# A change to a kernel

A Trainium2 kernel in raw Bass. Each change is traced through the code before it is run; then its result is given, and at the end why.

## The inputs

From the reference program:

~~~python
D_MODEL = 1024
BATCH = 1
SEQ = 128
DEPTH = 1
DEC_BATCH = 1
DEC_SEQ = 512
PAST_LEN = 128
GRID_W = 64
Q_BLOCK = 128
ROPE_THETA = 10000.0
LN_EPS = 1e-5
A_HEADS = 8
A_HEAD_DIM = 64
A_V_DIM = 2 * A_HEAD_DIM
B_HEADS = 16
B_KV_HEADS = 4
B_HEAD_DIM = 64
A_QK_W = A_HEADS * 2 * A_HEAD_DIM
A_V_W = A_HEADS * A_V_DIM
B_Q_W = B_HEADS * B_HEAD_DIM
B_KV_W = B_KV_HEADS * B_HEAD_DIM
IN_SPLITS = (A_QK_W, A_QK_W, A_V_W, B_Q_W, B_KV_W, B_KV_W, D_MODEL, D_MODEL)
IN_W = sum(IN_SPLITS)
IN_OFFSETS = [sum(IN_SPLITS[:i + 1]) for i in range(len(IN_SPLITS) - 1)]
N_GROUPS = 4
EXPERTS_PER_GROUP = 4
N_EXPERTS = N_GROUPS * EXPERTS_PER_GROUP
TOP_K_FINE = 2
EXPERT_FF = 512
DEEPNORM_ALPHA = (2 * DEPTH) ** 0.25
DEEPNORM_BETA = (8 * DEPTH) ** -0.25
kernel_name = "hybrid_diffattn_gqa_hiermoe_prefix_ctx_step"
~~~

The reference program's inputs, by name, type and shape:

~~~text
x_prompt: float32 [1, 128, 1024]
x_sample: float32 [1, 512, 1024]
cache_a_k: float32 [1, 1, 128, 8, 2, 64]
cache_a_v: float32 [1, 1, 128, 8, 128]
cache_b_k: float32 [1, 1, 128, 4, 64]
cache_b_v: float32 [1, 1, 128, 4, 64]
c: float32 [1, 1024]
c_ctx: float32 [1024]
w_ada: float32 [1, 1024, 6144]
b_ada: float32 [1, 6144]
w_in: float32 [1, 1024, 6656]
lambda_q1: float32 [1, 64]
lambda_k1: float32 [1, 64]
lambda_q2: float32 [1, 64]
lambda_k2: float32 [1, 64]
a_subln_g: float32 [1, 128]
b_q_g: float32 [1, 64]
b_k_g: float32 [1, 64]
w_br_a: float32 [1, 1024, 1024]
w_br_b: float32 [1, 1024, 1024]
w_o: float32 [1, 1024, 1024]
ln1_g: float32 [1, 1024]
ln1_b: float32 [1, 1024]
w_coarse: float32 [1, 1024, 4]
b_coarse: float32 [1, 4]
w_fine: float32 [1, 1024, 16]
b_fine: float32 [1, 16]
w_gate_up: float32 [1, 16, 1024, 1024]
w_down: float32 [1, 16, 512, 1024]
ln2_g: float32 [1, 1024]
ln2_b: float32 [1, 1024]
~~~

## The kernel

This version passes the check below. Parts that the changes do not touch are left out, as marked.

~~~python
import math
from contextlib import ExitStack
import numpy as np
import concourse.bass as bass
from concourse import mybir
F32 = mybir.dt.float32
F32R = mybir.dt.float32r
I32 = mybir.dt.int32
U32 = mybir.dt.uint32
ACT = mybir.ActivationFunctionType
ALU = mybir.AluOpType
AX = mybir.AxisListType
P = 128
D = 1024
KD = D // P
N_LAT = 512
N_CTX = 128
TL = N_LAT // P
NT = TL + 1
PROMPT = TL
GRID_W = 64
HD = 64
# ... lines 23 to 26 left out
NE = 16
# ... lines 28 to 32 left out
ALPHA = 2 ** 0.25
SCALE = HD ** -0.5
LAMBDA_INIT = 0.8 - 0.6 * math.exp(0.0)
CW = 512
# ... lines 37 to 45 left out
OVER = (PAIRS - NE) // P
TILES = NE + OVER
MORE = TILES - NE
# ... lines 49 to 54 stand in the diff
    for _ in range(3):
        link(dve.tensor_tensor(half, y, y, ALU.mult))
        link(dve.scalar_tensor_tensor(half, half, -0.5, v, ALU.mult, ALU.mult))
        link(dve.scalar_tensor_tensor(y, half, 1.5, y, ALU.add, ALU.mult))
def rsqrt_column(dve, link, y, v, t, shifted):
    link(dve.tensor_scalar(shifted, v.bitcast(I32), 1, None, ALU.logical_shift_right))
# ... lines 61 to 66 left out
    def link(ins):
        count[0] += 1
        ins.then_inc(sem, 1)
        eng.wait_ge(sem, count[0])
    return link
def over(ap, n, shape):
    return ap.unsqueeze(n).to_broadcast(shape)
def hybrid_step(nc, t):
    with ExitStack() as ctx:
        def sb(name, shape, dt=F32, stack=ctx):
            return stack.enter_context(nc.sbuf_tensor(name, shape, dt))
        def sem(name):
            return ctx.enter_context(nc.semaphore(name))
        def dram(name, shape, dt=F32):
            return nc.dram_tensor(name, shape, dt, kind="Internal").ap()
        pair = [ctx.enter_context(nc.psum_tensor(f"psum_pair{i}", [P, 2 * CW], F32)) for i in range(4)]
        q_scr = dram("q_transposed", (MAPS_A + B_HEADS, P, NT * P))
        k_scr = dram("k_transposed", (MAPS_A + B_KV, P, KCOL))
        va_scr = dram("values_a", (P, NT, D))
        vb_scr = dram("values_b", (P, NT, B_KV * HD))
        gate_scr = dram("gate_tanh", (NT, P, 2 * D))
# ... lines 88 to 101 stand in the diff
        w_raw = sb("w_raw", [P, NC_CH, 2, CW])
        w_parts = [sb("w_parts0", [P, 2, NC_CH, 2, CW], F32R)]
        sx = ExitStack()
# ... lines 105 to 117 left out
        tr_ready = sem("turned_ready")
# ... lines 119 to 164 left out
        N_TR = n
# ... lines 166 to 177 left out
        for i, (kind, b, ci, tt) in enumerate(units):
# ... lines 179 to 224 left out
        s3a = ExitStack()
        bundles = [(0, h) for h in range(A_HEADS)] + [(1, g) for g in range(B_KV)]
        sr = ExitStack()
        ada_ring = sb("ada_raw", [P, NC_CH, 2, CW], F32, sr)
        sr.close()
# ... lines 230 to 235 stand in the diff
        mod_parts = sb("mod_parts", [P, 2, CW], F32, s12)
        cond_cols = sb("cond_columns", [P, KD, 32], F32, s12)
        bias12 = sb("ada_bias", [N_ADA, CW], F32, s12)
        cache = sb("cache_k", [P, D + B_KV * HD], F32, s12)
        cosd = sb("rope_cos", [P, TL, HD], F32, s12)
        sind = sb("rope_sin", [P, TL, HD // 2], F32, s12)
        nsin = sb("rope_minus_sin", [P, TL, HD // 2], F32, s12)
        g_q = sb("b_q_gain", [P, HD], F32, s12)
        g_k = sb("b_k_gain", [P, HD], F32, s12)
# ... lines 245 to 275 left out
        PR, RR = 4, 16
# ... lines 277 to 317 left out
        def copy_turned(eng, copy, j):
# ... lines 319 to 322 left out
            dst = ptb[:, j % 2].rearrange("p k q -> p (k q)")[:, 0:w]
            copy(dst, pair[2][:, 0:w]).then_inc(pt_full[j % 2], 1)
        def load_qk(eng, bi, done):
# ... lines 326 to 330 left out
            for g in range(2):
                for part in range(2):
                    eng.dma_start(ktb[s][HD * part:HD * part + HD, 0:nk, g].bitcast(F32),
                                  k_scr[mk:mk + nk, HD * g:HD * g + HD].rearrange("m p q -> p m q")).then_inc(done, 16)
        def load_v(eng, bi, done):
            kind, h = bundles[bi]
            s, w = bi % 2, HD if kind else P
            eng.dma_start(vb[s][:, 0:NT, 0:w], (vb_scr if kind else va_scr)[:, :, w * h:w * h + w]).then_inc(done, 16)
            eng.dma_start(vb[s][:, NT, 0:w], t["cache_b_v"][0, 0, :, h] if kind else t["cache_a_v"][0, 0, :, h]).then_inc(done, 16)
        s4 = ExitStack()
# ... lines 341 to 355 stand in the diff
        rs4 = sb("row_rstd", [P, 1], F32, s4)
        hf4 = sb("row_root_step", [P, 1], F32, s4)
        sh4 = sb("row_shift", [P, 1], I32, s4)
        before = sb("earlier_tokens", [P, P], F32, s4)
        ones = sb("ones", [P, P], F32, s4)
        tab = sb("tables", [P, TAB_W], F32, s4)
        s4a = ExitStack()
        ot_hi.append(sb("oB_turned_hi", [P, KD, NT * P], F32R, s4a))
        ot_lo.append(sb("oB_turned_lo", [P, KD, NT * P], F32R, s4a))
# ... lines 365 to 376 left out
        yb = sb("y_rows", [P, 2, D], F32, s4b)
        xr = sb("x_rows", [P, 2, D], F32, s4b)
        ln1 = sb("ln1_gain_bias", [P, 2, D], F32, s4b)
        bc = sb("mod_rows", [P, 2, 3, D], F32, s4b)
        h2t = sb("h2_turned", [P, KD, P], F32, s4b)
        w_rt = sb("router_weights", [P, KD, NG + NE], F32, s4b)
        b_rt = sb("router_bias", [P, NG + NE], F32, s4b)
        s4b.close()
# ... lines 385 to 391 stand in the diff
        zv = sb("z_var", [P, NT], F32, s7)
        zr = sb("z_rstd", [P, NT], F32, s7)
        zn = sb("z_shift", [P, NT], F32, s7)
        zt = sb("z_root_step", [P, 1], F32, s7)
        zi = sb("z_root_bits", [P, 1], I32, s7)
        s7.close()
# ... lines 398 to 421 left out
        s6 = ExitStack()
        hi_c = sb("w_hi_c", [P, NC_CH, 2, CW], F32R, s6)
        lo_c = sb("w_lo_c", [P, NC_CH, 2, CW], F32R, s6)
        xs = sb("expert_in", [P, D], F32, s6)
        xt_hi = sb("expert_in_hi", [P, KD, P], F32R, s6)
        xt_lo = sb("expert_in_lo", [P, KD, P], F32R, s6)
        th = sb("gate_tanh_rows", [P, FF], F32, s6)
        ac = sb("expert_hidden", [P, FF], F32, s6)
# ... lines 430 to 435 stand in the diff
        ones_done = sem("ones_done")
# ... lines 437 to 443 stand in the diff
        xl_done = sem("expert_in_split")
        moe_used = sem("moe_chunks_used")
# ... lines 446 to 453 left out
        y_copied = sem("expert_out_copied")
        y_st = sem("expert_out_stored")
        y_free = sem("expert_out_free")
# ... lines 457 to 463 stand in the diff
        zn_done = sem("z_normed")
        zg_done = sem("z_scaled")
# ... lines 466 to 472 stand in the diff
            return ((w_raw, raw_in, NB), (raw_b, raw_b_in, 0), (raw_c, raw_c_in, 0))[place][0][:, c]
        def landed(place, turn, c):
# ... lines 475 to 513 left out
        x4_in = [sem(f"x_rows_in{i}") for i in range(2)]
        ya_done = sem("y_normed")
        x1_done = sem("x1_done")
# ... lines 517 to 524 stand in the diff
                tail_no["wo", tt, 0], tail_no["wo", tt, 1] = n, n + 1
                n += 2
            if tt >= 2:
# ... lines 528 to 533 left out
        N_PJ2, N_TR2 = n, N_TR + 4 * NT
# ... lines 535 to 538 left out
        def _(sp):
# ... lines 540 to 546 left out
            def ada_weights(ci):
                if ci >= 2 and ci != 4:
                    sp.wait_ge(pj_ready, pj_no[ada_unit[ci - 2 if ci < 4 else ci - 1]] + 1)
                for c in range(NC_CH):
                    dst, done, _ = ada_place(ci, c)
                    sp.dma_start(dst, ada_chunk(ci, c)).then_inc(done, 16)
# ... lines 553 to 558 left out
            for i, name in enumerate(("lambda_q1", "lambda_k1", "lambda_q2", "lambda_k2")):
                sp.dma_start(lam_in[:, i], t[name][0:1, :].to_broadcast([P, HD])).then_inc(lam_in_s, 16)
# ... lines 561 to 563 left out
            sp.dma_start(g_q[:], t["b_q_g"][0:1, :].to_broadcast([P, HD])).then_inc(cache_in, 16)
            sp.dma_start(g_k[:], t["b_k_g"][0:1, :].to_broadcast([P, HD])).then_inc(cache_in, 16)
            sp.dma_start(cache[:, 0:D], t["cache_a_k"][0, 0].rearrange("s h n d -> s (h n d)")).then_inc(cache_in, 16)
            sp.dma_start(cache[:, D:], t["cache_b_k"][0, 0].rearrange("s h d -> s (h d)")).then_inc(cache_in, 16)
            for tt in range(NT):
                dst = t["y_prompt"][0] if tt == PROMPT else t["y_sample"][0, tt * P:(tt + 1) * P]
                sp.dma_start(dst, t["ln2_b"][0:1, :].to_broadcast([P, D])).then_inc(out_cleared, 16)
# ... lines 571 to 596 left out
            for i, m in enumerate((2, 3, 4)):
                for cnd in range(2):
                    sp.dma_start(bc[:, cnd, i], mod_scr[cnd:cnd + 1, m * D:(m + 1) * D].to_broadcast([P, D])).then_inc(
# ... lines 600 to 606 left out
                sp.dma_start(w_raw[:, c], expert_chunk(0, 0, c)).then_inc(raw_in[c], 16)
            sp.wait_ge(pj_ready, last_no[NB - 1] + 1)
            for c in range(NC_CH):
# ... lines 610 to 615 stand in the diff
                for c in range(NC_CH):
                    sp.wait_ge(lo_done, NC_CH * (NB + q - 3) + c + 1)
                    sp.dma_start(landing(place, c), expert_chunk(bass.ds(e, 1), r, c).rearrange("p o k n -> p (o k) n")).then_inc(
                        landed(place, 0, c)[0], 16)
            sp.wait_ge(route_done, 1)
            middle = middle_tiles(sp)
            with sp.Fori(0, middle) as i:
# ... lines 623 to 625 left out
            expert_in(up_block(middle + 1), middle + 1, 1)
            expert_in(down_block(middle), middle, 2)
# ... lines 628 to 634 stand in the diff
            def split_hi(b):
                for c in range(NC_CH):
# ... lines 637 to 641 left out
                    act.copy(w_parts[b % 2][:, 0, c], w_raw[:, c]).then_inc(hi_done, 1)
            def after(i):
                kind = units[i][0]
                for j, n in zip(tst_no.get(i, []), tr_no[i]):
                    act.wait_ge(tr_ready, n + 1)
# ... lines 647 to 649 left out
                    act.activation(tst[:, j % TST, 0:nm].rearrange("p m q -> p (m q)"), turned(n)[:, 0:nm * P],
                                   ACT.Copy, scale=SCALE if kind in ("q", "bq") else 1.0).then_inc(tr_free[n % 2], 1)
            def post(i):
                kind, b, ci, tt = units[i]
                if kind == "ada":
                    act.wait_ge(pj_ready, pj_no[i] + 1)
                    if ci >= 2:
                        prev = [q for q, u in enumerate(units) if u[0] == "ada" and u[2] == ci - 2][0]
                        act.wait_ge(tr_ready, tr_no[prev][0] + 1)
                    act.copy(mod_parts[:, ci % 2], bank(pj_no[i])).then_inc(pj_free[pj_no[i] % 4], 1)
                elif kind in ("v", "g", "bkv"):
# ... lines 661 to 664 left out
                    if kind == "g":
                        act.activation(vst[:, j % 2], bank(n), ACT.Tanh, scale=0.5).then_inc(pj_free[n % 4], 1)
                    elif kind == "v":
                        act.copy(vst[:, j % 2], bank(n)).then_inc(pj_free[n % 4], 1)
                    else:
                        act.copy(vst[:, j % 2, 0:256], bank(n)[:, 256:512]).then_inc(v_out, 1)
# ... lines 671 to 679 left out
            act.activation(cond_t[:], cond[:], ACT.Tanh, scale=0.5).then_inc(cond_silu, 1)
            post(0)
            post(1)
            for k in range(KD):
                n = H_GROUP0 + k
                act.wait_ge(tr_ready, n + 1)
                act.copy(h_mod[:, k], turned(n)[:, 0:NT * P]).then_inc(tr_free[n % 2], 1)
# ... lines 687 to 689 left out
            for c in range(NC_CH):
                act.wait_ge(raw_in[c], 16)
                act.copy(w_parts[0][:, 0, c], w_raw[:, c]).then_inc(hi_done, 1)
                for k in (2 * c, 2 * c + 1):
                    act.wait_ge(tr_free[k % 2], (H_GROUP0 + k) // 2 + 1)
                    act.activation(h_mod[:, k, 0:N_LAT], h_mod[:, k, 0:N_LAT], ACT.Identity,
                                   bias=mod_t[:, k, 1:2], scale=mod_t[:, KD + k, 1:2])
                    act.activation(h_mod[:, k, N_LAT:], h_mod[:, k, N_LAT:], ACT.Identity,
                                   bias=mod_t[:, k, 0:1], scale=mod_t[:, KD + k, 0:1]).then_inc(hm_done, 1)
# ... lines 699 to 708 left out
            for j in range(NJ + 2):
                if j < NJ:
                    for m in [m for m in range(jobs[j][4], NM) if maps[m][0] == j]:
# ... lines 712 to 718 left out
                        act.activation(pbuf[:, m % PR, 0:w], spair(m)[:, 0:w], ACT.Exp, bias=nmax[:, m % RR:m % RR + 1],
                                       accum_out=rsum[:, m % RR:m % RR + 1]).then_inc(e_done, 1)
                if 2 <= j and not copied_by_dve(j - 2):
                    copy_turned(act, act.copy, j - 2)
            def load_o(z):
                if z < 2 * NT:
                    if z >= OS:
                        act.wait_ge(tr_ready, TR_O + z - OS + 1)
# ... lines 727 to 730 left out
                    act.dma_start(oin[:, z % OS], o_scr[tt, :, c0:c0 + D]).then_inc(o_in[z % OS], 16)
# ... lines 732 to 737 left out
            def round_o(z):
                n = TR_O + z
                cols = slice((z % NT) * P, (z % NT + 1) * P)
                act.wait_ge(tr_ready, n + 1)
# ... lines 742 to 744 left out
                act.activation(ot_hi[z // NT][:, :, cols], src, ACT.Copy,
                               scale=gcol[:] if z < NT else 1.0).then_inc(oh_done, 1)
            def round_merged(tt):
                n = TR_M + tt
                act.wait_ge(tr_ready, n + 1)
                act.activation(ot_hi[0][:, :, tt * P:(tt + 1) * P], turned(n)[:].rearrange("p (k q) -> p k q", q=P),
                               ACT.Copy, scale=0.5).then_inc(mh_done, 1)
# ... lines 752 to 770 left out
            for tt in range(NT):
                n = TR_H + tt
                act.wait_ge(tr_ready, n + 1)
                if tt:
                    act.wait_ge(pj_ready, tail_no["L", tt - 1] + 1)
                act.copy(h2t[:].rearrange("p k q -> p (k q)"), turned(n)[:]).then_inc(tr_free[n % 2], 1)
            act.wait_ge(exp_in, 1)
            act.activation(ee[:], ex[:], ACT.Exp).then_inc(exp_out, 1)
            for sm in (xh_done, th_done, ah_done, y_copied):
                act.nop().then_inc(sm, OFF)
            def split_hi_moe(block):
                q, place, turn = block
                for c in range(NC_CH):
# ... lines 784 to 786 left out
                    act.copy(expert_hi(place, c), landing(place, c)).then_inc(hi_done, 1)
            def round_x(tile):
                act.wait_ge(x_turned, tile + 1 + OFF)
                act.copy(xt_hi[:].rearrange("p k q -> p (k q)"), pair[1][:]).then_inc(xh_done, 1)
            def gate_tanh(tile, q):
                act.wait_ge(moe_used, used(q + 1))
                act.wait_ge(hid_done, tile + OFF)
                act.activation(th[:], pair[0][:, 0:FF], ACT.Tanh, scale=0.5).then_inc(th_done, 1)
# ... lines 795 to 801 stand in the diff
                               scale=0.5).then_inc(ah_done, 1)
            act.wait_ge(pj_ready, last_no[NB - 1] + 1)
            split_hi_moe((0, 0, 0))
            split_hi_moe((1, 1, 0))
            act.wait_ge(route_done, 1)
            middle = middle_tiles(act)
# ... lines 808 to 822 left out
            split_hi_moe(down_block(middle))
            gate_tanh(middle + 1, gate_block(middle + 1)[0])
            split_hi_moe(last_block(middle + 1))
# ... lines 826 to 849 stand in the diff
            def split_lo(b):
                for c in range(NC_CH):
# ... lines 852 to 854 left out
            def split_heads(i, src, nh):
                j = hl_no[i]
                if j >= 2:
                    dve.wait_ge(tr_ready, tr_no[hl_users[j - 2]][-1] + 1)
# ... lines 859 to 863 left out
            def rope(x, nh, tt, free):
# ... lines 865 to 867 left out
                xs = x.rearrange("p (m d) -> p m d", m=nh)
# ... lines 869 to 880 left out
            def post(i):
# ... lines 882 to 908 left out
                elif kind in ("bq", "bkv"):
# ... lines 910 to 920 left out
                    dve.tensor_tensor(qn[:, 0:w].rearrange(s3, d=HD), bank(n)[:, 0:w].rearrange(s3, d=HD),
                                      over(rs8[:, 0:nh], 2, [P, nh, HD]), ALU.mult).then_inc(pj_free[n % 4], 1)
                    dve.wait_ge(pj_free[n % 4], n // 4 + 1)
                    if kind == "bkv" and tt == PROMPT:
                        s = pst_no[i]
                        dve.wait_ge(pst_st[s % 2], 16 * (s // 2))
                        dst = pst[:, s % 2, 0:w]
                    else:
                        dst = qn[:, 0:w]
# ... lines 930 to 936 left out
            def after(i):
# ... lines 938 to 941 left out
                dve.wait_ge(tr_ready, n + 1)
                if ci < 4:
                    dst = mod_t[:, 4 * ci:4 * ci + 4].rearrange("p k c -> p (k c)")
                    if ci < 2:
                        dve.tensor_copy(dst, turned(n)[:, 0:8]).then_inc(tr_free[n % 2], 1)
                    else:
                        dve.tensor_scalar(dst, turned(n)[:, 0:8], 1.0, None, ALU.add).then_inc(tr_free[n % 2], 1)
                    dve.wait_ge(tr_free[n % 2], n // 2 + 1)
                    dve.nop().then_inc(mod_done, 1)
# ... lines 951 to 961 left out
            dve.tensor_copy(pick_rows[:], over(ident[0:N_ADA, 0:N_ADA], 2, [N_ADA, N_ADA, 2])).then_inc(pick_done, 1)
# ... lines 963 to 995 left out
            dve.tensor_reduce(lam_s[:], lam_in[:, 0:4:2], AX.X, ALU.add).then_inc(lam_sem, 1)
# ... lines 997 to 1033 left out
            def norm_o(z):
# ... lines 1035 to 1041 left out
                dve.tensor_tensor(o, o, over(ors[:], 2, [P, A_HEADS, P]), ALU.mult).then_inc(on_done, 1)
# ... lines 1043 to 1057 left out
            def merge(v):
# ... lines 1059 to 1067 left out
                    dve.tensor_tensor(part, part, gated[:], ALU.add).then_inc(mg_done, 1)
                else:
                    dve.nop().then_inc(mg_done, 1)
# ... lines 1071 to 1077 stand in the diff
            for v in range(4 * NT):
                if v < 2 * NT:
                    rest_o(v)
# ... lines 1081 to 1096 left out
            def row_norm(src, dst, factor, shift, done):
# ... lines 1098 to 1102 left out
                dve.scalar_tensor_tensor(dst, dst, rs4[:], shift, ALU.mult, ALU.add).then_inc(sm, 1)
                dve.wait_ge(sm, val)
            def first_norm(tt):
                cnd = 0 if tt == PROMPT else 1
                y = yb[:, tt % 2]
                if tt >= 2:
                    dve.wait_ge(x1_st[tt % 2], 16 * (tt // 2))
# ... lines 1110 to 1145 left out
            dve.wait_ge(h2_done, NT)
            dve.wait_ge(x1_st[0], 16 * 3)
            dve.wait_ge(x1_st[1], 16 * 2)
# ... lines 1149 to 1166 left out
            for i in range(2):
                link(dve.tensor_tensor(choice[i][:], over(oh_g[:], 3, [P, NT, NG, EPG]),
                                       over(pk[i][:], 2, [P, NT, NG, EPG]), ALU.mult))
            pick = [x[:].rearrange("p t g e -> p t (g e)") for x in choice]
            dve.tensor_tensor(mask[:], pick[0], pick[1], ALU.add).then_inc(mask_done, 1)
# ... lines 1172 to 1177 stand in the diff
            tile_sum = pair[0][:, NT * NE:2 * NT * NE].rearrange("p (t e) -> p t e", e=NE)
            link(dve.tensor_copy(posn[:, 0:NT].rearrange("p t e -> p (t e)"), pair[0][:, 0:NT * NE]))
# ... lines 1180 to 1196 left out
            link(dve.scalar_tensor_tensor(p16, pos, float(P), over(v2[:], 1, [P, NT, NE]), ALU.is_ge, ALU.mult))
            link(dve.tensor_tensor(pos, pos, p16, ALU.add))
            link(dve.tensor_tensor(pos, pos, over(v1, 1, [P, NT, NE]), ALU.add))
            for i in range(2):
# ... lines 1201 to 1206 stand in the diff
                                   over(tab[:, T_MORE:T_MORE + MORE], 2, [P, MORE, NE]), ALU.is_le))
            link(dve.tensor_reduce(cf[:, 1 + NE:], cle[:], AX.X, ALU.add))
            link(dve.tensor_scalar(cf[:, 1 + NE:], cf[:, 1 + NE:], float(NE - 1), None, ALU.min))
            dve.tensor_copy(ctl[:], cf[:]).then_inc(route_done, 1)
            for sm in (xl_done, silu_done, hid_done, al_done):
                dve.nop().then_inc(sm, OFF)
# ... lines 1213 to 1218 left out
            def rest_x(tile):
                dve.wait_ge(xh_done, tile + 1 + OFF)
                dve.tensor_tensor(xt_lo[:].rearrange("p k q -> p (k q)"), pair[1][:],
                                  xt_hi[:].rearrange("p k q -> p (k q)").bitcast(F32), ALU.subtract).then_inc(xl_done, 1)
            def silu(tile):
                dve.wait_ge(th_done, tile + 1 + OFF)
                dve.wait_ge(aturned, tile + OFF)
                dve.scalar_tensor_tensor(ac[:], th[:], 1.0, pair[0][:, 0:FF], ALU.add, ALU.mult).then_inc(silu_done, 1)
            def times_up(tile, q):
                dve.wait_ge(moe_used, used(q + 1))
                dve.wait_ge(silu_done, tile + 1 + OFF)
                dve.tensor_tensor(ac[:], ac[:], pair[0][:, FF:], ALU.mult).then_inc(hid_done, 1)
            def rest_hidden(tile):
                dve.wait_ge(ah_done, tile + 1 + OFF)
# ... lines 1233 to 1238 stand in the diff
            split_lo_moe((1, 1, 0))
            split_lo_moe(gate_block(1))
# ... lines 1241 to 1254 left out
            split_lo_moe(down_block(middle))
            silu(middle + 1)
            split_lo_moe(last_block(middle + 1))
            times_up(middle + 1, up_block(middle + 1)[0])
            rest_hidden(middle + 1)
# ... lines 1260 to 1270 stand in the diff
                dve.wait_ge(zq_done, tt + 1)
                link(dve.tensor_scalar(zv[:, c], zq[:, c], 1.0 / D, EPS, ALU.mult, ALU.add))
                rsqrt_column(dve, link, zr[:, c], zv[:, c], zt[:], zi[:])
# ... lines 1274 to 1281 stand in the diff
                if tt >= 2:
                    gain_z(tt - 2)
# ... lines 1284 to 1286 left out
        def _(pe):
# ... lines 1288 to 1323 left out
            def turn(i):
                kind, b, ci, tt = units[i]
                if kind == "ada":
# ... lines 1327 to 1340 left out
                    last.then_inc(tr_ready, 1)
# ... lines 1342 to 1351 left out
                last.then_inc(tr_ready, 1)
# ... lines 1353 to 1360 left out
            for k in range(KD):
# ... lines 1362 to 1365 left out
                last.then_inc(tr_ready, 1)
# ... lines 1367 to 1426 left out
            def turn_rows(n, src):
# ... lines 1428 to 1430 left out
                last.then_inc(tr_ready, 1)
# ... lines 1432 to 1450 left out
            for v in range(4 * NT):
# ... lines 1452 to 1459 left out
                three_passes(bank(n), ot_hi[br][:, :, cols], ot_lo[br][:, :, cols], b, KD).then_inc(pj_ready, 1)
# ... lines 1461 to 1465 left out
            for tt in range(NT + 2):
                if tt < NT:
                    for h in range(2):
# ... lines 1469 to 1474 left out
                        three_passes(bank(n), ot_hi[0][:, :, cols], ot_lo[0][:, :, cols], b, KD).then_inc(pj_ready, 1)
                if tt >= 2:
                    q = tt - 2
                    pe.wait_ge(s4b_in, 6 * 16)
                    pe.wait_ge(h2_done, q + 1)
# ... lines 1480 to 1491 left out
            for i in range(2):
                pe.wait_ge(tr_free[i], (N_TR2 + 1 - i) // 2)
# ... lines 1494 to 1497 left out
            for sm in (x_turned, moe_used, aturned):
                pe.nop().then_inc(sm, OFF)
            def turn_x(tile):
                pe.wait_ge(xs_in, 16 * (tile + 1))
                for k in range(KD):
                    last = pe.transpose(pair[1][:, k * P:(k + 1) * P], xs[:, k * P:(k + 1) * P], ident[:])
                last.then_inc(x_turned, 1)
            def half_of_hidden(tile, block, r):
                q, place, _ = block
                if r == 0:
                    pe.wait_ge(xl_done, tile + 1 + OFF)
                    pe.wait_ge(hid_done, tile + OFF)
# ... lines 1510 to 1519 left out
            def down(tile, block):
                q, place, _ = block
                pe.wait_ge(al_done, tile + 1 + OFF)
                pe.wait_ge(y_copied, tile + OFF)
# ... lines 1524 to 1533 left out
            def turn_hidden(tile):
                pe.wait_ge(hid_done, tile + 1 + OFF)
# ... lines 1536 to 1538 left out
            pe.wait_ge(route_done, 1)
            middle = middle_tiles(pe)
# ... lines 1541 to 1557 left out
        def _(pool):
# ... lines 1559 to 1578 left out
            def store_prompt_k(i):
                kind, b, ci, tt = units[i]
                s = pst_no[i]
                if kind == "k":
                    pool.wait_ge(pj_free[pj_no[i] % 4], pj_no[i] // 4 + 1)
                    dst = t["new_a_k"][0, 0].rearrange("s h n d -> s (h n d)")[:, (ci - 2) * CW:(ci - 1) * CW]
                    pool.dma_start(dst, pst[:, s % 2]).then_inc(pst_st[s % 2], 16)
# ... lines 1586 to 1589 left out
            def store_turned(i):
# ... lines 1591 to 1594 left out
                if kind in ("q", "bq"):
                    m0, nm = (8 * ci if kind == "q" else MAPS_A + 8 * (ci - 6)), 8
                    dst = q_scr[m0:m0 + nm, :, tt * P:(tt + 1) * P]
                else:
                    m0, nm = {"k": (8 * (ci - 2), 8), "ck": (8 * ci, 8)}.get(kind, (MAPS_A, B_KV))
                    dst = k_scr[m0:m0 + nm, :, key_col(tt):key_col(tt) + P]
                pool.dma_start(dst.rearrange("m p q -> p m q"), tst[:, j % TST, 0:nm]).then_inc(st, 16)
            def after(i):
# ... lines 1603 to 1605 left out
                if i in ms_no:
                    n, m = tr_no[i][0], ms_no[i]
                    pool.wait_ge(tr_free[n % 2], n // 2 + 1)
                    pool.dma_start(mod_scr[:, ci * CW:(ci + 1) * CW], mst[:, m % 2]).then_inc(ms_st[m % 2], 16)
# ... lines 1610 to 1629 left out
            pool.wait_ge(h_done, KD)
# ... lines 1631 to 1643 left out
            def load_gate(v):
                if v >= 2:
                    pool.wait_ge(mg_done, v - 1)
                c0 = (v // NT % 2) * D + (v // (2 * NT)) * CW
# ... lines 1648 to 1650 left out
            pool.dma_start(before[:], t["k_before"]).then_inc(tab_in, 16)
            pool.dma_start(tab[:], t["k_tab"][0:1, :].to_broadcast([P, TAB_W])).then_inc(tab_in, 16)
# ... lines 1653 to 1661 stand in the diff
                pool.dma_start(ln1[:, i], t["ln1_b" if i else "ln1_g"][0:1, :].to_broadcast([P, D])).then_inc(s4b_in, 16)
            for w, b, c0, c1 in (("w_coarse", "b_coarse", 0, NG), ("w_fine", "b_fine", NG, NG + NE)):
                pool.dma_start(w_rt[:, :, c0:c1], t[w][0].rearrange("(k p) n -> p k n", p=P)).then_inc(s4b_in, 16)
                pool.dma_start(b_rt[:, c0:c1], t[b][0:1, :].to_broadcast([P, c1 - c0])).then_inc(s4b_in, 16)
            pool.wait_ge(s4b_in, 6 * 16)
# ... lines 1667 to 1714 stand in the diff
                pool.wait_ge(zg_done, tt + 1)
                pool.dma_start(dst, ya[:, tt], accum_op=ALU.add).then_inc(out_st, 16)
# ... lines 1717 to 1726 left out
def shape_constants():
# ... lines 1728 to 1730 left out
    rows = np.repeat(np.arange(N_LAT // GRID_W, dtype=f), GRID_W)
# ... lines 1732 to 1763 left out
~~~

## The check

Each version is built for the chip and then run in the instruction-level simulator with its race detector on. The run must end, and the outputs must be finite and agree with the reference within bounds. A version can fail by a data race, a semaphore race, a deadlock, NaN or inf, wrong values, a read of memory that it has not written, or a refusal by the build. The simulator fills memory that was never written with NaN and refuses most reads of bytes that still belong to an earlier tile.

## Change 1, to the kernel above

~~~diff
--- before.py
+++ after.py
@@ -49,6 +49,8 @@
 T_TRI, T_ROW, T_PRI, T_PAIR, T_TILE, T_MORE = np.cumsum([0, NE * NE, NE, NG, MORE // 2, TILES]).tolist()
 TAB_W = T_MORE + MORE
 OFF = 3
+TCOLS = 32
+NOBODY = 4096
 def rsqrt(dve, link, y, v, half, shifted):
     link(dve.tensor_scalar(shifted, v.bitcast(I32), 1, None, ALU.logical_shift_right))
     link(dve.tensor_scalar(y.bitcast(I32), shifted, -1.0, float(RSQRT_MAGIC), ALU.mult, ALU.add))
@@ -88,14 +90,15 @@
         mod_scr = dram("modulation", (2, 6 * D))
         o_scr = dram("attention_out", (NT, P, 2 * D))
         x1_scr = dram("x_after_ln1", (NT, P, D))
-        slots_scr = dram("expert_rows", ((TILES + 1) * P, D))
+        table_scr = dram("slot_table", (P * TCOLS, 4), U32)
+        h2_scr = dram("h2_rows", (NT * P, D))
+        pair_scr = dram("pair_rows", (2 * NT * P, D))
         ident = sb("identity", [P, P])
         pick_cols = sb("pick_cols", [P, 2])
         pick_rows = sb("pick_rows", [N_ADA, N_ADA, 2])
         cond = sb("cond", [P, KD, 2])
         cond_t = sb("cond_tanh", [P, KD, 2])
         mod_t = sb("mod_transposed", [P, 2 * KD, 2])
-        lam_in = sb("lambda_vectors", [P, 4, HD])
         lam_s = sb("lambda_sums", [P, 2])
         lam_e = sb("lambda_exps", [P, 2])
         nlam = sb("minus_lambda", [P, 1])
@@ -230,6 +233,7 @@
         qtb = [sb("q_bundle0", [P, REP, NT * P], F32R, s3a)]
         ktb = [sb("k_bundle0", [P, 2, 2, KCOL], F32R, s3a)]
         vb = [sb("v_bundle0", [P, NT + 1, P], F32, s3a)]
+        lam_in = sb("lambda_vectors", [P, 4, HD], F32, s3a)
         s12 = ExitStack()
         h_hi = sb("h_hi", [P, KD, NT * P], F32R, s12)
         h_lo = sb("h_lo", [P, KD, NT * P], F32R, s12)
@@ -341,15 +345,20 @@
         sw = ExitStack()
         raw_b = sb("w_raw_b", [P, NC_CH, 2, CW], F32, sw)
         raw_c = sb("w_raw_c", [P, NC_CH, 2, CW], F32, sw)
+        x1_b = sb("x1_rows_b", [P, 2, D], F32, sw)
         sw.close()
         ot_hi = [sb("oA_turned_hi", [P, KD, NT * P], F32R, s4)]
         ot_lo = [sb("oA_turned_lo", [P, KD, NT * P], F32R, s4)]
         rows = sb("rows", [P, NT, D], F32, s4)
         logit = sb("logits", [P, NT, NG + NE], F32, s4)
         slot_i = sb("slot_of_pair", [P, NT, 2], U32, s4)
-        pair_w = sb("weight_of_pair", [P, NT, 2], F32, s4)
+        words = sb("words_of_pair", [P, NT, 2, 4], U32, s4)
+        pair_w = words[:, :, :, 2].bitcast(F32)
+        pos_bits = sb("position_bits", [P, NT, 2], U32, s4)
+        table = sb("words_of_slot", [P, TCOLS, 4], U32, s4)
+        row_now = sb("rows_wanted", [P, 1], U32, s4)
+        out_now = sb("rows_written", [P, 4], U32, s4)
         ctl = sb("control", [P, 1 + TILES], I32, s4)
-        zero = sb("zeros", [P, P], F32, s4)
         st4 = sb("row_stats", [P, 12], F32, s4)
         mv4 = sb("row_mean_var", [P, 2], F32, s4)
         va4 = sb("row_var", [P, 1], F32, s4)
@@ -385,7 +394,6 @@
         s7 = ExitStack()
         ya = sb("first_expert_rows", [P, NT, D], F32, s7)
         yc = sb("second_expert_rows", [P, NT, D], F32, s7)
-        xq = sb("x1_rows", [P, NT, D], F32, s7)
         zs = sb("z_sums", [P, NT], F32, s7)
         zm = sb("z_minus_mean", [P, NT], F32, s7)
         zq = sb("z_squares", [P, NT], F32, s7)
@@ -430,6 +438,7 @@
         at_hi = sb("hidden_hi", [P, KF, P], F32R, s6)
         at_lo = sb("hidden_lo", [P, KF, P], F32R, s6)
         yo = sb("expert_out_rows", [P, D], F32, s6)
+        x1_c = sb("x1_rows_c", [P, D], F32, s6)
         s6.close()
         exp_in = sem("route_exp_in")
         exp_out = sem("route_exp_out")
@@ -437,7 +446,15 @@
         mask_done = sem("mask_done")
         pre_done = sem("positions_done")
         route_done = sem("route_done")
-        scat_st = sem("rows_scattered")
+        slot_done = sem("slots_done")
+        words_set = sem("pair_words_set")
+        blank_st = sem("slot_table_cleared")
+        scat_st = sem("slot_words_scattered")
+        table_in = sem("slot_table_in")
+        h2_st = sem("h2_stored")
+        xs_clear = sem("expert_in_cleared")
+        row_set = sem("rows_wanted_set")
+        pool_turn = sem("gpsimd_turns")
         xs_in = sem("expert_in")
         x_turned = sem("expert_in_turned")
         xh_done = sem("expert_in_hi_done")
@@ -457,7 +474,6 @@
         s7_in = sem("gate2_in")
         y_in = [sem(f"pair_rows_in{i}") for i in range(NT)]
         x7_in = [sem(f"x1_rows_in{i}") for i in range(NT)]
-        w_first = sem("first_rows_weighted")
         z_done = sem("z_done")
         zq_done = sem("z_squares_done")
         zr_done = sem("z_rstd_done")
@@ -466,7 +482,8 @@
         out_cleared = sem("out_set_to_bias")
         out_st = sem("out_stored")
         moe_over = sem("moe_over")
-        ln2, g2 = rows[:, 0:2], rows[:, 2:4]
+        ln2_g, g2 = rows[:, 0], rows[:, 1:3]
+        xq = [rows[:, 3], rows[:, 4], x1_b[:, 0], x1_b[:, 1], x1_c[:]]
         w_gu = t["w_gate_up"][0].rearrange("e (k p) n -> p e k n", p=P)
         w_dn = t["w_down"][0].rearrange("e (k p) n -> p e k n", p=P)
         def landing(place, c):
@@ -517,8 +534,6 @@
         x1_st = [sem(f"x1_stored{i}") for i in range(2)]
         h2_done = sem("h2_done")
         h2t_done = sem("h2_turned_done")
-        zero_done = sem("zeros_set")
-        zero_st = sem("expert_rows_cleared")
         tail_no, n = {}, N_PJ + 4 * NT
         for tt in range(NT + 2):
             if tt < NT:
@@ -610,6 +625,12 @@
                 sp.dma_start(raw_b[:, c], expert_chunk(0, 1, c)).then_inc(raw_b_in[c], 16)
             for c in range(NC_CH):
                 sp.dma_start(raw_c[:, c], expert_chunk(1, 0, c)).then_inc(raw_c_in[c], 16)
+            sp.wait_ge(tr_ready, N_TR2)
+            sp.wait_ge(h2_st, 16 * NT)
+            sp.wait_ge(x1_st[0], 16 * 3)
+            sp.wait_ge(x1_st[1], 16 * 2)
+            for tt in range(NT):
+                sp.dma_start(xq[tt], x1_scr[tt]).then_inc(x7_in[tt], 16)
             def expert_in(block, tile, r):
                 q, place, _ = block
                 e = sp.value_load(ctl[0:1, bass.ds(1 + tile, 1)], min_val=0, max_val=NE - 1)
@@ -628,7 +649,8 @@
             expert_in(last_block(middle + 1), middle + 1, 2)
             sp.wait_ge(moe_over, 1)
             for tt in range(NT):
-                sp.dma_start(xq[:, tt], x1_scr[tt]).then_inc(x7_in[tt], 16)
+                sp.dma_start(ya[:, tt], pair_scr[tt * P:(tt + 1) * P]).then_inc(y_in[tt], 16)
+                sp.dma_start(yc[:, tt], pair_scr[(NT + tt) * P:(NT + tt + 1) * P]).then_inc(y_in[tt], 16)
             sp.wait_ge(out_st, 16 * NT)
         @block.scalar
         def _(act):
@@ -795,7 +817,7 @@
             def take_out(tile, q):
                 act.wait_ge(moe_used, used(q + 1))
                 act.wait_ge(y_free, tile + OFF)
-                act.copy(yo[:], pair[3][:]).then_inc(y_copied, 1)
+                act.activation(yo[:], pair[3][:], ACT.Copy, scale=out_now[:, 2:3].bitcast(F32)).then_inc(y_copied, 1)
             def round_hidden(tile):
                 act.wait_ge(aturned, tile + 1 + OFF)
                 act.activation(at_hi[:].rearrange("p k q -> p (k q)"), pair[2][:, 0:FF], ACT.Copy,
@@ -826,24 +848,19 @@
             take_out(middle, down_block(middle)[0])
             round_hidden(middle + 1)
             take_out(middle + 1, last_block(middle + 1)[0])
-            def weight_first(tt):
-                act.wait_ge(y_in[tt], 32)
-                act.activation(ya[:, tt], ya[:, tt], ACT.Copy, scale=pair_w[:, tt, 0:1]).then_inc(w_first, 1)
             def square_z(tt):
                 act.wait_ge(z_done, tt + 1)
                 act.activation(yc[:, tt], ya[:, tt], ACT.Square, bias=zm[:, tt:tt + 1],
                                accum_out=zq[:, tt:tt + 1]).then_inc(zq_done, 1)
             def norm_z(tt):
                 act.wait_ge(zr_done, tt + 1)
-                act.activation(xq[:, tt], ya[:, tt], ACT.Identity, bias=zn[:, tt:tt + 1],
+                act.activation(yc[:, tt], ya[:, tt], ACT.Identity, bias=zn[:, tt:tt + 1],
                                scale=zr[:, tt:tt + 1]).then_inc(zn_done, 1)
-            for tt in range(NT + 2):
+            for tt in range(NT + 1):
                 if tt < NT:
-                    weight_first(tt)
-                if 1 <= tt <= NT:
-                    square_z(tt - 1)
-                if tt >= 2:
-                    norm_z(tt - 2)
+                    square_z(tt)
+                if tt:
+                    norm_z(tt - 1)
         @block.vector
         def _(dve):
             link = chain(dve, dve_link)
@@ -1071,7 +1088,6 @@
                 dve.wait_ge(mg_done, v + 1)
             norm_o(0)
             dve.wait_ge(pv_ready, NJ)
-            dve.memset(zero[:], 0.0).then_inc(zero_done, 1)
             dve.wait_ge(gcol_in, 16)
             dve.tensor_scalar(gcol[:], gcol[:], 1.0 - LAMBDA_INIT, None, ALU.mult).then_inc(gcol_done, 1)
             dve.wait_ge(gcol_done, 1)
@@ -1172,6 +1188,7 @@
             dve.wait_ge(exp_out, 1)
             link(dve.tensor_reduce(den[:], ee[:, :, 0:NG], AX.X, ALU.add))
             link(dve.scalar_tensor_tensor(den[:], ee[:, :, NG], 1.0, den[:], ALU.add, ALU.mult))
+            dve.wait_ge(words_set, 2)
             link(dve.reciprocal(pair_w[:, :, 0], den[:]))
             link(dve.tensor_tensor(pair_w[:, :, 1], pair_w[:, :, 0], ee[:, :, NG], ALU.mult))
             dve.wait_ge(pre_done, 1)
@@ -1201,6 +1218,9 @@
                 link(dve.tensor_tensor(p16, pos, pick[i], ALU.mult))
                 link(dve.tensor_reduce(slotf[:, :, i], p16, AX.X, ALU.add))
             link(dve.tensor_copy(slot_i[:], slotf[:]))
+            link(dve.tensor_scalar(pos_bits[:], slot_i[:], P - 1, 5, ALU.bitwise_and, ALU.logical_shift_left))
+            link(dve.tensor_scalar(slot_i[:], slot_i[:], 7, None, ALU.logical_shift_right))
+            dve.tensor_tensor(slot_i[:], slot_i[:], pos_bits[:], ALU.bitwise_or).then_inc(slot_done, 1)
             link(dve.tensor_scalar(cf[:, 0:1], ovc[:, NE - 1:NE], float(NE - 2), None, ALU.add))
             link(dve.tensor_copy(cf[:, 1:1 + TILES], tab[:, T_TILE:T_TILE + TILES]))
             link(dve.tensor_tensor(cle[:], over(ovc[:], 1, [P, MORE, NE]),
@@ -1233,6 +1253,7 @@
                 dve.scalar_tensor_tensor(at_lo[:].rearrange("p k q -> p (k q)"), pair[2][:, 0:FF], 0.5,
                                          at_hi[:].rearrange("p k q -> p (k q)").bitcast(F32),
                                          ALU.mult, ALU.subtract).then_inc(al_done, 1)
+            dve.memset(xs[:], 0.0).then_inc(xs_clear, 1)
             dve.wait_ge(route_done, 1)
             middle = middle_tiles(dve)
             split_lo_moe((0, 0, 0))
@@ -1260,11 +1281,11 @@
             def combine(tt):
                 cnd = 0 if tt == PROMPT else 1
                 y = ya[:, tt]
-                dve.wait_ge(w_first, tt + 1)
-                link(dve.scalar_tensor_tensor(y, yc[:, tt], pair_w[:, tt, 1:2], y, ALU.mult, ALU.add))
+                dve.wait_ge(y_in[tt], 32)
+                link(dve.tensor_tensor(y, y, yc[:, tt], ALU.add))
                 link(dve.tensor_tensor(y, y, g2[:, cnd], ALU.mult))
                 dve.wait_ge(x7_in[tt], 16)
-                link(dve.scalar_tensor_tensor(y, xq[:, tt], ALPHA, y, ALU.mult, ALU.add, accum_out=zs[:, tt:tt + 1]))
+                link(dve.scalar_tensor_tensor(y, xq[tt], ALPHA, y, ALU.mult, ALU.add, accum_out=zs[:, tt:tt + 1]))
                 dve.tensor_scalar(zm[:, tt:tt + 1], zs[:, tt:tt + 1], -1.0 / D, None, ALU.mult).then_inc(z_done, 1)
             def root_z(tt):
                 c = slice(tt, tt + 1)
@@ -1274,8 +1295,8 @@
                 dve.tensor_tensor(zn[:, c], zm[:, c], zr[:, c], ALU.mult).then_inc(zr_done, 1)
             def gain_z(tt):
                 dve.wait_ge(zn_done, tt + 1)
-                dve.tensor_tensor(ya[:, tt], xq[:, tt], ln2[:, 0], ALU.mult).then_inc(zg_done, 1)
-            dve.wait_ge(s7_in, 64)
+                dve.tensor_tensor(ya[:, tt], yc[:, tt], ln2_g, ALU.mult).then_inc(zg_done, 1)
+            dve.wait_ge(s7_in, 48)
             for tt in range(NT + 2):
                 if tt < NT:
                     combine(tt)
@@ -1653,9 +1674,11 @@
             for v in range(4 * NT - 2):
                 load_gate(v + 2)
                 if v == 0:
-                    pool.wait_ge(zero_done, 1)
-                for i in range(2 * v, min(2 * v + 2, TILES + 1)):
-                    pool.dma_start(slots_scr[i * P:(i + 1) * P].rearrange("p (k c) -> p k c", c=P), over(zero[:], 1, [P, KD, P])).then_inc(zero_st, 16)
+                    pool.iota(words[:, :, :, 0], [[P, NT], [NT * P, 2]], base=0, channel_multiplier=1).then_inc(words_set, 1)
+                    pool.iota(words[:, :, :, 1:4], [[P, NT], [0, 2], [0, 3]], base=0, channel_multiplier=1).then_inc(words_set, 1)
+                    pool.iota(table[:], [[0, TCOLS], [0, 4]], base=NOBODY, channel_multiplier=0).then_inc(words_set, 1)
+                    pool.wait_ge(words_set, 3)
+                    pool.dma_start(table_scr.rearrange("(p n) w -> p n w", n=TCOLS), table[:]).then_inc(blank_st, 16)
             pool.wait_ge(mg_done, 4 * NT)
             pool.wait_ge(pj_ready, N_PJ + 4 * NT)
             for i in range(2):
@@ -1667,48 +1690,57 @@
             for tt in range(NT):
                 pool.wait_ge(x1_done, tt + 1)
                 pool.dma_start(x1_scr[tt], yb[:, tt % 2]).then_inc(x1_st[tt % 2], 16)
-            pool.wait_ge(h2_done, NT)
+                pool.wait_ge(h2_done, tt + 1)
+                pool.dma_start(h2_scr[tt * P:(tt + 1) * P], rows[:, tt]).then_inc(h2_st, 16)
             pool.wait_ge(x1_st[0], 48)
             pool.wait_ge(x1_st[1], 32)
-            pool.wait_ge(route_done, 1)
-            pool.wait_ge(zero_st, 16 * (TILES + 1))
+            pool.wait_ge(h2_st, 16 * NT)
+            pool.wait_ge(tr_ready, N_TR2)
+            pool.dma_start(ln2_g, t["ln2_g"][0:1, :].to_broadcast([P, D])).then_inc(s7_in, 16)
+            for c in range(2):
+                pool.dma_start(g2[:, c], mod_scr[c:c + 1, 5 * D:6 * D].to_broadcast([P, D])).then_inc(s7_in, 16)
+            pool.wait_ge(blank_st, 16)
+            pool.wait_ge(slot_done, 1)
             for tt in range(NT):
                 for c in range(2):
-                    pool.indirect_dma_start(out=slots_scr, out_offset=bass.IndirectOffsetOnAxis(ap=slot_i[:, tt, c:c + 1], axis=0),
-                                            in_=rows[:, tt], in_offset=None).then_inc(scat_st, 16)
+                    pool.indirect_dma_start(out=table_scr, out_offset=bass.IndirectOffsetOnAxis(ap=slot_i[:, tt, c:c + 1], axis=0),
+                                            in_=words[:, tt, c], in_offset=None).then_inc(scat_st, 16)
+            pool.wait_ge(scat_st, 16 * 2 * NT)
+            pool.dma_start(table[:], table_scr.rearrange("(p n) w -> p n w", n=TCOLS)).then_inc(table_in, 16)
+            pool.wait_ge(route_done, 1)
             middle = middle_tiles(pool)
-            pool.nop().then_inc(y_free, OFF)
-            pool.wait_ge(scat_st, 16 * 2 * NT)
-            slot_tiles = slots_scr.rearrange("(n p) c -> n p c", p=P)
-            pool.dma_start(xs[:], slot_tiles[0]).then_inc(xs_in, 16)
-            for c in range(2):
-                pool.dma_start(g2[:, c], mod_scr[c:c + 1, 5 * D:6 * D].to_broadcast([P, D])).then_inc(s7_in, 16)
-                pool.dma_start(ln2[:, c], t["ln2_b" if c else "ln2_g"][0:1, :].to_broadcast([P, D])).then_inc(s7_in, 16)
-            def load_rows(tile):
-                pool.wait_ge(x_turned, tile + OFF)
-                pool.dma_start(xs[:], slot_tiles[bass.ds(tile, 1)].rearrange("o p c -> (o p) c")).then_inc(xs_in, 16)
-            def store_rows(tile, more):
+            pool.wait_ge(xs_clear, 1)
+            pool.wait_ge(table_in, 16)
+            last_token, last_pair = pool.to_reg(NT * P - 1), pool.to_reg(2 * NT * P - 1)
+            def gather(who):
+                pool.indirect_dma_start(out=xs[:], out_offset=None, in_=h2_scr, in_offset=bass.IndirectOffsetOnAxis(ap=who, axis=0),
+                                        bounds_check=last_token, oob_is_err=False).then_inc(xs_in, 16)
+            gather(table[:, 0, 1:2])
+            pool.tensor_copy(out_now[:], table[:, 0]).then_inc(y_free, OFF)
+            def store_rows(tile, left):
                 pool.wait_ge(y_copied, tile + 1 + OFF)
-                pool.dma_start(slot_tiles[bass.ds(tile, 1)].rearrange("o p c -> (o p) c"), yo[:]).then_inc(y_st, 16)
-                if more:
-                    load_rows(tile + 3)
+                pool.nop().then_inc(pool_turn, 1)
+                pool.indirect_dma_start(out=pair_scr, out_offset=bass.IndirectOffsetOnAxis(ap=out_now[:, 0:1], axis=0), in_=yo[:],
+                                        in_offset=None, bounds_check=last_pair, oob_is_err=False).then_inc(y_st, 16)
+                if left > 1:
+                    pool.wait_ge(x_turned, tile + 3 + OFF)
+                    pool.tensor_copy(row_now[:], table[:, bass.ds(tile + 3, 1), 1]).then_inc(row_set, 1)
+                    pool.wait_ge(row_set, tile + 1)
+                    pool.nop().then_inc(pool_turn, 1)
+                    gather(row_now[:])
                 pool.wait_ge(y_st, 16 * (tile + 1))
-                pool.nop().then_inc(y_free, 1)
+                if left:
+                    pool.tensor_copy(out_now[:], table[:, bass.ds(tile + 1, 1)].rearrange("p o w -> p (o w)")).then_inc(y_free, 1)
             for tile in (1, 2):
                 pool.wait_ge(x_turned, tile + OFF)
-                pool.dma_start(xs[:], slot_tiles[tile]).then_inc(xs_in, 16)
+                gather(table[:, tile, 1:2])
             with pool.Fori(0, middle) as i:
-                store_rows(i, True)
-            store_rows(middle, False)
-            store_rows(middle + 1, False)
+                store_rows(i, 2)
+            store_rows(middle, 1)
+            pool.wait_ge(y_free, middle + 1 + OFF)
+            store_rows(middle + 1, 0)
             pool.wait_ge(xs_in, 16 * (middle + 3))
             pool.nop().then_inc(moe_over, 1)
-            def gather(tt):
-                for c, dst in enumerate((ya, yc)):
-                    pool.indirect_dma_start(out=dst[:, tt], out_offset=None, in_=slots_scr,
-                                            in_offset=bass.IndirectOffsetOnAxis(ap=slot_i[:, tt, c:c + 1], axis=0)).then_inc(y_in[tt], 16)
-            for tt in range(NT):
-                gather(tt)
             pool.wait_ge(out_cleared, 16 * NT)
             for tt in range(NT):
                 dst = t["y_prompt"][0] if tt == PROMPT else t["y_sample"][0, tt * P:(tt + 1) * P]
~~~

### Trace

1. Hunks in order.
   - TCOLS and NOBODY are added.
   - DRAM `table_scr`, `h2_scr` and `pair_scr` replace `slots_scr`. `lam_in` moves to s3a.
   - sw gains `x1_b`. In s4, `words`, `pos_bits`, `table`, `row_now` and `out_now` replace `pair_w` and `zero`. s7 loses `xq`, and s6 gains `x1_c`.
   - New semaphores appear. `ln2_g`, `g2` and `xq` become views of `rows`, `x1_b` and `x1_c`.
   - SP loads x1 early, then `ya` and `yc` from `pair_scr`.
   - ACT scales by `out_now[:, 2:3]`; `weight_first` goes.
   - DVE loses the zero memset, waits on `words_set`, computes table addresses, clears `xs`, and has a changed combine.
   - Pool does iotas, h2 stores, the word scatter, the table reload, and indirect gathers and scatters per tile.

2. Sizes. There are 1280 pairs, so OVER = 1264 // 128 = 9, TILES = 25, MORE = 9. `cf[:, 0:1]` is over + 14, so middle is at most 23. The last tile is 24, and the deepest prefetch column is middle - 1 + 3 = 25, below TCOLS = 32. Column 25 stays NOBODY.

3. Addresses. Slot s becomes `(s & 127) << 5 | s >> 7`, that is p*32 + tile, matching the view `"(p n) w -> p n w"`. `pos_bits` is linked before `slot_i` is shifted in place, and that is linked before the OR. All are U32, so the bit operations are exact. The Pool scatter waits `slot_done`, which follows all of them.

4. Pair words. Word 0 is tt*128 + c*640 + p, the row that SP later reads from `pair_scr[(NT + tt) * P:...]` for c = 1. Words 1 to 3 are the token. DVE writes word 2 (`pair_w`). Could the iota overwrite the weight? `dve.wait_ge(words_set, 2)` stands before the reciprocal, and the third increment comes from a later Pool instruction writing `table`. The weight writes are linked and precede `slot_done`, so the scatter sees them.

5. When does the iota write s4 bytes that attention may still use? It follows `load_gate(2)`, which waits `mg_done` >= 1. DVE reaches that merge only after `dve.wait_ge(pv_ready, NJ)`. The neighbour `before`, in the same stack, is loaded by Pool even earlier. Nothing new is exposed in the printed lines.

6. Table. `words_set` 3 precedes the blank store; `blank_st` 16 precedes the scatters; `scat_st` 160 covers all ten before the reload; `table_in` precedes the first use. The reload rewrites `table` after the blank store read it, so that WAR is closed too.

7. h2 stores. Pool now waits `h2_done` tt+1 before storing x1 of tt+1. Could DVE be stuck? `first_norm(tt)` for tt >= 2 waits only for x1 store tt-2. Store tt is issued before the h2 wait of tt, so `first_norm(tt+2)` is served. `yb` has two places, and the h2 body is left out, but h2 of tt depending on x1 store tt+1 would need a lag of three tiles.

8. Reuse of `rows`. Readers of h2 are PE's turns and the h2 stores. SP and Pool both wait `tr_ready` N_TR2, which is N_TR + 20 (10 O, 5 M, 5 H), and `h2_st` 80. Both close before `xq[0]`, `xq[1]`, `ln2_g` and `g2` are loaded. x1 data is complete at `x1_st` 48 and 32. Three Pool loads give `s7_in` 48, as DVE waits.

9. `x1_b`. raw_b and raw_c are 16 KiB each, `x1_b` 8 KiB: 40 KiB, exactly ot_hi plus ot_lo A (2 x 20 KiB). It overlies the end of `ot_lo[0]`, whose last reader is a wo matmul. The last H turns follow those on PE, and MATMULs complete in program order as the Trainium skill's TensorE page states, so N_TR2 closes it.

10. `x1_c`. In s6 the offsets in KiB are hi_c 0, lo_c 16, xs 32, xt_hi 36, xt_lo 40, th 44, ac 46, at_hi 48, at_lo 50, yo 52, x1_c 56 to 60. s7 now ends just past 40, so `ya`, `yc` and the z columns miss it. From a shared base, s4b holds yb 8, xr 8, ln1 8, bc 24, h2t 4 and under 1 of router data: below 53. The early load misses the logit matmuls still running. Lines 398 to 421 are left out, so routing scratch cannot be placed. s6 at 60 stays at or below the old s7 peak.

11. `xs` memset. DVE issues it after the routing work. Bytes 32 to 36 were bc or oB space, whose readers are DVE work that DVE has itself waited for (`h2_done`) or PE work that DVE awaited through the logits. The first gather waits `xs_clear`. Rows skipped as out of bounds hold zero or older finite rows, so no NaN enters.

12. Gather runs. Tile 0 is unconditional. Tiles 1 and 2 wait `x_turned` 4 and 5. Trip i gathers i+3 after `x_turned` i+3+OFF, and PE turns a tile only after its `xs_in`. So no two gathers are in flight, and `row_now` is rewritten only after its previous gather landed. `row_set` reaches i+1 in trip i. Total `xs_in` is 16*(middle+3), as the closing wait says.

13. `out_now`. The initial copy adds OFF to `y_free`; take_out(0) needs OFF. Trip i waits `y_copied` i+1+OFF, scatters, waits `y_st` 16*(i+1), then rewrites `out_now` and adds one. ACT's scale read and the scatter's index read are both finished by then. After the loop `y_free` reaches middle+1+OFF, which both Pool and take_out(middle+1) wait for. For the last tile left = 0 removes only the rewrite of `out_now` and its increment, which nobody awaits. `pool_turn` has no printed waiter.

14. Does the gather see fresh `row_now`? `pool.wait_ge(row_set, tile + 1)` precedes it. Before a scatter the `y_copied` wait implies ACT passed `y_free`, hence that the copy completed.

15. NOBODY = 4096 exceeds 639 and 1279, so both bounds drop it. Its scale bits are a tiny finite float. All 1280 pairs lie in tiles 0 to middle+1, so `pair_scr` is fully written before `moe_over`, which follows the last `y_st`.

16. Tail. SP puts two loads on each `y_in[tt]`, and DVE waits 32. ACT squares into `yc` after `z_done`, then norm_z overwrites it after `zr_done`, which DVE gives only after `zq_done`. gain_z(tt-2) needs norm_z(tt-2), in ACT trip tt-1, needing root_z of DVE trip tt-1: no cycle. `ln2_b` is unneeded, as the outputs are preset to it.

17. `lam_in` sits at 10 + 12 + 3 = 25 KiB in s3a if REP is 4 and KCOL 768, past the 16 KiB `ada_raw` overlay. It follows `vb`, and s12 begins behind it. What sx covered is left out.

18. Weighing: no count, order or range fails in the printed lines. The riskiest new accesses are the early `x1_c` and `x1_b` loads into reused space, closed by `sp.wait_ge(tr_ready, N_TR2)` and the offsets of steps 9 and 10. What is left is unseen placement (sx, routing scratch) and builder legality of iota or dynamic slices. The forecast is a pass.

Verdict before the run: it passes the check (chance of passing: 73 in 100).

### Result

The version passed the check. It also gave the right result on a Trainium2 chip.

## Why change 1 passed

A near version read memory that it had not written, or went out of bounds:

~~~text
RuntimeError: Attempt to read data for sbuf tensor words_of_pair (id: 76) accessed memory that's potentially conflicting with
  - p_unnormed (line 79, 
~~~

From that version to this one:

~~~diff
--- before.py
+++ after.py
@@ -455,4 +455,5 @@
         xs_clear = sem("expert_in_cleared")
         row_set = sem("rows_wanted_set")
+        pool_turn = sem("gpsimd_turns")
         xs_in = sem("expert_in")
         x_turned = sem("expert_in_turned")
@@ -1675,5 +1676,5 @@
                 if v == 0:
                     pool.iota(words[:, :, :, 0], [[P, NT], [NT * P, 2]], base=0, channel_multiplier=1).then_inc(words_set, 1)
-                    pool.iota(words[:, :, :, 1], [[P, NT], [0, 2]], base=0, channel_multiplier=1).then_inc(words_set, 1)
+                    pool.iota(words[:, :, :, 1:4], [[P, NT], [0, 2], [0, 3]], base=0, channel_multiplier=1).then_inc(words_set, 1)
                     pool.iota(table[:], [[0, TCOLS], [0, 4]], base=NOBODY, channel_multiplier=0).then_inc(words_set, 1)
                     pool.wait_ge(words_set, 3)
@@ -1711,17 +1712,20 @@
             pool.wait_ge(xs_clear, 1)
             pool.wait_ge(table_in, 16)
+            last_token, last_pair = pool.to_reg(NT * P - 1), pool.to_reg(2 * NT * P - 1)
             def gather(who):
                 pool.indirect_dma_start(out=xs[:], out_offset=None, in_=h2_scr, in_offset=bass.IndirectOffsetOnAxis(ap=who, axis=0),
-                                        bounds_check=NT * P - 1, oob_is_err=False).then_inc(xs_in, 16)
+                                        bounds_check=last_token, oob_is_err=False).then_inc(xs_in, 16)
             gather(table[:, 0, 1:2])
             pool.tensor_copy(out_now[:], table[:, 0]).then_inc(y_free, OFF)
             def store_rows(tile, left):
                 pool.wait_ge(y_copied, tile + 1 + OFF)
+                pool.nop().then_inc(pool_turn, 1)
                 pool.indirect_dma_start(out=pair_scr, out_offset=bass.IndirectOffsetOnAxis(ap=out_now[:, 0:1], axis=0), in_=yo[:],
-                                        in_offset=None, bounds_check=2 * NT * P - 1, oob_is_err=False).then_inc(y_st, 16)
+                                        in_offset=None, bounds_check=last_pair, oob_is_err=False).then_inc(y_st, 16)
                 if left > 1:
                     pool.wait_ge(x_turned, tile + 3 + OFF)
                     pool.tensor_copy(row_now[:], table[:, bass.ds(tile + 3, 1), 1]).then_inc(row_set, 1)
                     pool.wait_ge(row_set, tile + 1)
+                    pool.nop().then_inc(pool_turn, 1)
                     gather(row_now[:])
                 pool.wait_ge(y_st, 16 * (tile + 1))
~~~

The easiest place to break is the fourth word of each pair. `in_=words[:, tt, c]` sends four words per pair to `table_scr`. Word 0 comes from the iota on `words[:, :, :, 0]`. Word 2 gets its weight from the DVE writes to `pair_w`. Nothing computes a meaningful word 3, and no printed line uses it as a value: the indices use words 0 and 1, the scale word 2.

The line that keeps it right is `pool.iota(words[:, :, :, 1:4], [[P, NT], [0, 2], [0, 3]], ...)`. It fills words 1 to 3, and `dve.wait_ge(words_set, 2)` lets the weight overwrite word 2 only afterwards. Every scattered byte then has a writer under its own name.

The near version's iota wrote only `words[:, :, :, 1]`, leaving word 3 unwritten. Its message reports a read of `words_of_pair` that potentially conflicts with `p_unnormed`, an earlier tensor on those bytes. The reader is likely the first scatter; the message excerpt does not name it. The rule is the check's stated refusal to read bytes that still belong to an earlier tile. Because word 3 is only carried along, its missing writer alone would likely not give wrong values on a chip (not run). The other lines that differ, `pool_turn` and the two `to_reg` bounds, write no byte of `words`, so they do not bear on this message; what they are for is not shown.

The trace in hindsight. The forecast was right. Step 4 came nearest: "Words 1 to 3 are the token" states the coverage that matters. It did not set that beside the four-word scatter or ask who writes word 3, so the risk that the near version met was closed only in passing. Step 18 put the risk in `x1_b` and `x1_c` instead. 

Step 10 assumed a shared base, step 17 assumed REP and KCOL, and step 16 took the place of `root_z` from a left-out line. The result settles, for the checked run, the builder's acceptance of the iotas and dynamic slices and the unseen placement left open in step 18.

To carry over. When a change packs several fields into one record that a DMA moves whole, list a writer for every word of the record, including words that nobody uses, since this simulator refuses a read of bytes still belonging to an earlier tensor.
